# A change to a kernel

A Trainium2 kernel in raw Bass. Each change is traced through the code before it is run; then its result is given, and at the end why.

## The inputs

From the reference program:

~~~python
D_MODEL = 1024
BATCH = 1
SEQ = 256
DEPTH = 1
D_RNN = 1024
RNN_BLOCKS = 8
RNN_BW = D_RNN // RNN_BLOCKS
CONV_W = 4
LRU_C = 8.0
N_HEADS = 8
HEAD_DIM = 128
D_ATTN = N_HEADS * HEAD_DIM
MOBA_BLOCK = 256
MOBA_TOPK = 3
Q_CHUNK = 32
N_BRANCH = 2
D_FF = 2816
FFN_CONV_W = 3
D_IN = 2 * D_RNN + 3 * D_ATTN + N_BRANCH * D_MODEL
EPS = 1e-6
NEG = -1e30
ROPE_THETA = 10000.0
BLOCK = 128
HEAD_DIM_2 = 64
SWA_HEADS = 8
SWA_KV_HEADS = 2
SWA_GROUP = SWA_HEADS // SWA_KV_HEADS
WINDOW = 128
MLA_HEADS = 8
MLA_NOPE_DIM = 64
MLA_ROPE_DIM = 32
MLA_V_DIM = 64
MLA_QK_DIM = MLA_NOPE_DIM + MLA_ROPE_DIM
Q_LORA_RANK = 384
KV_LORA_RANK = 256
D_FF_2 = -(-8 * D_MODEL // (3 * 256)) * 256
IN_SIZES = [
    SWA_HEADS * HEAD_DIM_2,
    SWA_KV_HEADS * HEAD_DIM_2,
    SWA_KV_HEADS * HEAD_DIM_2,
    Q_LORA_RANK,
    KV_LORA_RANK,
    MLA_ROPE_DIM,
    D_MODEL,
    D_MODEL,
]
IN_WIDTH = int(sum(IN_SIZES))
IN_OFFSETS = [int(v) for v in np.cumsum(IN_SIZES)[:-1]]
def setup_inputs(seed=0):
    out = dict(first_inputs(seed))
    for name, value in second_inputs(seed + 1).items():
        if name != "x":
            out[name + "_2"] = value
    return out
def setup_inputs(seed=0):
    import zlib
    import numpy as np
    out = dict(_drawn_inputs(seed))
    spreads = {}
    factors = {'norm1_g': 6.286,
     'conv_b': 3.466,
     'b_r': 8.0,
     'b_i': 8.0,
     'q_norm_g': 8.0,
     'k_norm_g': 8.0,
     'norm2_g': 3.353,
     'ffn_conv_b': 8.0,
     'mix_norm_g_2': 8.0,
     'swa_sinks_2': 165.083,
     'q_norm_g_2': 8.0,
     'kv_norm_g_2': 8.0,
     'ffn_norm_g_2': 13.455,
     'final_norm_g_2': 23.969}
    for name, (base, spread) in spreads.items():
        noise = np.random.default_rng([zlib.crc32(name.encode()), seed]).standard_normal(out[name].shape)
        drawn = base * np.exp(spread * noise) if base else spread * noise
        out[name] = __import__('jax').numpy.asarray(drawn.astype(out[name].dtype))
    for name, factor in factors.items():
        out[name] = (out[name] * factor).astype(out[name].dtype)
    return out
~~~

## The kernel

This version passes the check below. Parts that the changes do not touch are left out, as marked.

~~~python
import numpy as np
import concourse.bass as bass
from concourse import mybir
from contextlib import ExitStack
P = 128
SEQ = 256
HALVES = SEQ // P
D = 1024
KD = D // P
FF = 2816
FT = FF // P
HEADS = 8
SLAB = 2048
WIDE = SLAB // KD
RING = 3
EPS = 1e-6
NEG = -1e30
KW = 4
FKW = 3
D_IN2 = 3488
SEQ_COLS = 1440
QLAT, KVLAT = 384, 256
OFF_KA, OFF_VA, OFF_QL, OFF_KVL, OFF_KR = 512, 640, 768, 1152, 1408
MLA_D, NOPE, ROPE, VD = 96, 64, 32, 64
PARAMS = ("norm1_g", "conv_w", "conv_b", "b_r", "b_i", "lru_lambda", "norm2_g", "mix_norm_g_2", "ffn_norm_g_2",
          "q_norm_g_2", "kv_norm_g_2", "q_norm_g", "k_norm_g", "ffn_conv_w", "ffn_conv_b")
PCOLS = (KD, KW * KD, KD, KD, KD, KD, KD, KD, KD, QLAT // P, KVLAT // P, 1, 1, FKW * FT, FT)
G1, CONVW, CONVB, BR, BI, LAM, G2, MIXG, FFNG, QLG, KVLG, QG, KG, FCONV, _ = (
    sum(PCOLS[:i]) for i in range(len(PCOLS)))
def slab_plan():
    plan = [("w_in", "cols", WIDE * i) for i in range(8)]
    plan += [("w_ri", "blocks", 0)]
    plan += [("w_in", "cols", WIDE * i) for i in range(8, 28)]
    plan += [(w, "cols", WIDE * i) for w in ("w_proj_rnn", "w_proj_attn", "w_out") for i in range(4)]
    ffn1 = len(plan)
    plan += [("ffn1", "loop", i) for i in range(3 * (FF // WIDE))]
    plan += [("w_in_2", "cols", WIDE * i) for i in range(6)]
    plan += [("w_in_2", "cols", SEQ_COLS + WIDE * i) for i in range(4)]
    plan += [("w_uq_2", "rows3", 0), ("w_uq_2", "rows3", QLAT), ("w_ukv_2", "rows2", 0)]
    plan += [("w_in_2", "cols", SEQ_COLS + WIDE * i) for i in range(4, 8)]
    plan += [("w_o_swa_2", "swa", 512 * i) for i in range(2)]
    plan += [("w_o_mla_2", "rows4", 512 * i) for i in range(2)]
    plan += [("w_out_2", "cols", WIDE * i) for i in range(4)]
    ffn2 = len(plan)
    plan += [("ffn2", "loop", i) for i in range(3 * (FF // WIDE))]
    return plan, ffn1, ffn2
PLAN, FFN1, FFN2 = slab_plan()
SLABS = len(PLAN)
STEPS = FF // WIDE
S_XR, S_G, S_RI, S_Q, S_K, S_V, S_GATE, S_PR, S_PA, S_OUT = 0, 4, 8, 9, 13, 17, 21, 29, 33, 37
S_RNN = S_Q + 3
S2_SEQ, S2_GA, S2_UQ, S2_UKV, S2_GB = FFN1 + 33, FFN1 + 39, FFN1 + 43, FFN1 + 45, FFN1 + 46
S2_OSWA, S2_OMLA, S2_OUT = FFN1 + 50, FFN1 + 52, FFN1 + 54
def group_plan():
    groups = []
    for s, (_, kind, _) in enumerate(PLAN):
        if kind == "loop":
            if s in (FFN1, FFN2):
                groups += [(s, i, "dve") for i in range(2 * STEPS)]
        elif kind == "blocks":
            groups += [(s, i, "act") for i in range(8)]
        elif S_Q <= s < S_GATE or S2_SEQ <= s < S2_GA:
            groups.append((s, 0, "act"))
        elif S2_UQ <= s < S2_UKV:
            groups += [(s, i, "act") for i in range(2)]
        elif s == S2_UKV:
            groups += [(s, i, ("dve", "act")[i % 2]) for i in range(4)]
        elif S2_OSWA <= s < S2_OUT:
            groups += [(s, i, "dve") for i in range(2)]
        else:
            groups.append((s, 0, "dve"))
    return groups
GROUPS = group_plan()
GROUP_OF = {(s, i): g for g, (s, i, _) in enumerate(GROUPS)}
def emptied(g):
    who = GROUPS[g][2]
    return who, sum(1 for x in GROUPS[:g + 1] if x[2] == who)
LAG_S, LAG_E, LAG_N, LAG_PT, LAG_PV = 1, 2, 3, 4, 5
def steps_at(s):
    if S_GATE <= s < S_PR + LAG_PV:
        return [s - S_GATE]
    if S2_GA <= s <= S2_OMLA:
        first = sum(STEPS_AT[:s - S2_GA])
        return [100 + first + i for i in range(STEPS_AT[s - S2_GA])]
    return []
STEPS_AT = [0, 2, 2, 1, 1, 1, 1, 2, 2, 2, 2, 2, 2, 1]
def early_att(s):
    return S_GATE < s < S_PA or S2_GA < s < S2_OUT
def late_cut(s):
    return S2_UQ <= s <= S2_UKV
def gate_of(s):
    if S2_GA <= s < S2_UQ:
        return s - S2_GA
    if S2_GB <= s < S2_OSWA:
        return s - S2_GB + S2_UQ - S2_GA
    return None
def unit_of(step):
    if 0 <= step < HEADS:
        return step
    if 100 <= step < 100 + 2 * HEADS:
        return step - 100 + HEADS
    return None
def program(nc, t):
    f32, f32r = mybir.dt.float32, mybir.dt.float32r
    ALU, ACT, AX = mybir.AluOpType, mybir.ActivationFunctionType, mybir.AxisListType.X
    with ExitStack() as ctx:
        def sb(name, shape, dt=f32):
            return ctx.enter_context(nc.sbuf_tensor(name, shape, dt))
        def sem(name):
            return ctx.enter_context(nc.semaphore(name))
# ... lines 111 to 114 left out
        X = sb("x_res", [P, KD, SEQ])
        XA = sb("xa", [P, SLAB])
        GG = sb("gg", [P, SLAB])
        VV = sb("vv", [P, SLAB])
        T0 = sb("gate0", [P, KD, SEQ])
        T1 = sb("gate1", [P, KD, SEQ])
        QK = sb("qk", [P, 2 * SLAB])
# ... lines 122 to 142 left out
        rstd_sq = sb("rstd_sq", [P, 2])
# ... lines 144 to 158 left out
        SQ = VV[:, :].rearrange("p (k n) -> p k n", k=KD)
# ... lines 160 to 165 left out
        v_s = VV[:, :].rearrange("p (h d) -> p h d", h=HALVES)
        rnn_t = pr[:, :, :].rearrange("p a n -> p (a n)")[:, 0:4 * SEQ].rearrange("p (a n) -> p a n", a=4)
        rnn_sq = sm[:, :, :].rearrange("p a n -> p (a n)")[:, 0:2 * SEQ].rearrange("p (a n) -> p a n", a=2)
        rope_t = T1[:, 0:4, :]
        def kv_parts(bank, h, c):
            src = bank[:, :].rearrange("p (n d) -> p n d", n=4)
            return ((kf[:, h, 4 * c:4 * c + 4, 0:NOPE], src[:, :, 0:NOPE]),
                    (vb[:, h, 4 * VD * c:4 * VD * c + 4 * VD].rearrange("p (n d) -> p n d", n=4), src[:, :, NOPE:P]))
        u2 = QK[:, 0:HALVES * SEQ_COLS].rearrange("p (h d) -> p h d", h=HALVES)
# ... lines 175 to 184 left out
        actf = QK[:, 2048:2560].rearrange("p (m n) -> p m n", m=2)
        act_parts = [tuple(a[:, 2 * i:2 * i + 2, :] for a in pairs[1]) for i in range(2)]
        fing = T0[:, 0:4, :].rearrange("p k n -> p (k n)")
        frow_g = QK[0:1, 3072:4096]
        outp = GG[:, :].rearrange("p (h d) -> p h d", h=HALVES)
        ps = [ctx.enter_context(nc.psum_tensor(f"ps{i}", [P, 512], f32)) for i in range(8)]
        PST, PSS, PSPT, PSPV, PSA, PSB = ps[2], (ps[3], ps[7]), (ps[4], ps[6]), ps[5], ps[6], ps[7]
        in_x = [sem("in_x0"), sem("in_x1")]
        in_par, in_misc, in_fing, out_done = sem("in_par"), sem("in_misc"), sem("in_fing"), sem("out_done")
        raw_in = [sem(f"raw_in{i}") for i in range(RING)]
        hi_ready, lo_ready, down_used = sem("hi_ready"), sem("lo_ready"), sem("down_used")
        group_done = sem("group_done")
        bank_free = {"act": sem("bank_free_act"), "dve": sem("bank_free_dve")}
# ... lines 198 to 209 left out
        qk_ss, qk_scaled, v_ready = sem("qk_ss"), sem("qk_scaled"), sem("v_ready")
# ... lines 211 to 223 left out
        U2_FREE = [emptied(GROUP_OF[(s, 0)])[1] for s in range(S2_SEQ, S2_GA)]
        POOL_MERGES = 2
        CQ_ROUND = ((0, 1), (2, 3), (4,))
# ... lines 227 to 240 left out
        def x_value(n, c):
            if n == 0:
                return in_x[c // 4], 16
            if n == 2:
                return x_ready, c // 2 + 1
            return bank_free["dve"], emptied(GROUP_OF[((S_OUT if n == 1 else S2_OUT) + c // 2, 0)])[1]
        def raw_value(s):
            return 32 * (s // RING + 1)
        @block.sync
        def _(sp_eng):
            e = sp_eng
            def halves(slot, src_of, view):
                for a in range(2):
                    e.dma_start(view[64 * a:64 * a + 64], src_of(a)).then_inc(raw_in[slot], 16)
            def load(s):
                name, kind, arg = PLAN[s]
                slot = s % RING
                if s >= RING:
                    e.wait_ge(lo_ready, s - RING + 1)
                r = raw[slot]
                if kind == "blocks":
                    for i, w in enumerate(("w_r", "w_i")):
                        e.dma_start(r[:, 1024 * i:1024 * i + 1024].rearrange("p (n d) -> p n d", n=8),
                                    t[w][0].rearrange("n c d -> c n d")).then_inc(raw_in[slot], 16)
                    return
                w = t[name][0]
                if kind == "cols":
                    width = min(WIDE, w.shape[1] - arg)
                    view = r[:, :].rearrange("p (k n) -> p k n", k=KD)[:, :, 0:width]
                    src = w.rearrange("(k a p) n -> a p k n", a=2, p=64)
                    halves(slot, lambda a: src[a][:, :, arg:arg + width], view)
                elif kind == "swa":
                    view = r[:, :].rearrange("p (k n) -> p k n", k=4)
# ... lines 274 to 280 left out
            def load_cols(s, slot, name, j, free=True):
                if free:
                    e.wait_ge(lo_ready, s - RING + 1)
                src = t[name][0].rearrange("(k a p) n -> a p k n", a=2, p=64)
                view = raw[slot][:, :].rearrange("p (k n) -> p k n", k=KD)
                halves(slot, lambda a: src[a][:, :, bass.ts(j, WIDE)], view)
            def load_down(s, slot, name, j):
                e.wait_ge(lo_ready, s - RING + 1)
                src = t[name][0].rearrange("(j k a p) n -> a p j k n", k=2, a=2, p=64)
                view = raw[slot][:, :].rearrange("p (k n) -> p k n", k=2)
                halves(slot, lambda a: src[a][:, j], view)
            def ffn(base, up, gate, down):
                load_cols(base, base % RING, up, 0)
                load_cols(base + 1, (base + 1) % RING, gate, 0)
                with e.Fori(1, STEPS) as j:
                    s = j * 3 + (base - 1)
                    load_cols(s, (base + 2) % RING, up, j)
                    load_cols(s + 1, base % RING, gate, j)
                    load_down(s + 2, (base + 1) % RING, down, j - 1)
                load_down(base + 3 * STEPS - 1, (base + 3 * STEPS - 1) % RING, down, STEPS - 1)
# ... lines 301 to 325 left out
        def _(e):
            count = [0]
            def link(ins):
                count[0] += 1
                ins.then_inc(act_step, 1)
                e.wait_ge(act_step, count[0])
            def hi(slot, raw_v, used):
                e.wait_ge(raw_in[slot], raw_v)
                if used:
                    e.wait_ge(*used)
                e.activation(whi[slot][:, :], raw[slot][:, :], ACT.Copy).then_inc(hi_ready, 1)
            def pre(s):
                if s < SLABS:
                    hi(s % RING, raw_value(s), used_value(s - RING) if s >= RING else None)
            def free_bank(ins):
                ins.then_inc(bank_free["act"], 1)
            def norm_hi(n, gains, h_dst, chunks):
                for c in chunks:
                    e.wait_ge(*x_value(n, c))
                    e.activation(h_dst[:, c, :], X[:, c, :], ACT.Copy, scale=gains[:, c:c + 1]).then_inc(h_hi, 1)
            def squares(n, i):
                e.activation(SQ[:, 2 * i:2 * i + 2, :], X[:, 2 * i:2 * i + 2, :], ACT.Square).then_inc(sq_ready, 1)
            def roots(n, seq):
                e.wait_ge(ssum, n + 1)
                if seq:
                    e.activation(root2[:, :], PSB[:, 0:2], ACT.Sqrt, bias=epst[:, :], scale=1.0 / D).then_inc(rms_root2, 1)
                e.activation(root[:, :], PSA[:, 0:SEQ], ACT.Sqrt, bias=epst[:, :], scale=1.0 / D).then_inc(rms_root, 1)
# ... lines 353 to 399 left out
            e.wait_ge(raw_in[0], raw_value(0))
            e.activation(whi[0][:, 0:SLAB // 2], raw[0][:, 0:SLAB // 2], ACT.Copy).then_inc(first_hi, 1)
            e.activation(whi[0][:, SLAB // 2:], raw[0][:, SLAB // 2:], ACT.Copy).then_inc(hi_ready, 1)
            e.wait_ge(in_par, 16)
            norm_hi(0, pcol[:, G1:G1 + KD], pairs[0][0], range(KD))
# ... lines 405 to 407 left out
            e.wait_ge(sp_in, 1)
            e.activation(sp[:, 1, :], sp[:, 0, :], ACT.Exp, scale=-1.0).then_inc(sp_exp, 1)
            pre(2)
            def xa_parts(s):
                e.wait_ge(xa_ready, s + 1)
                e.activation(pairs[1][0][:, 2 * s:2 * s + 2, :], xa[:, 2 * s:2 * s + 2, :], ACT.Copy).then_inc(xa_hi, 1)
            for s in range(S_XR, S_G):
                if s == S_XR:
                    roots(0, True)
                pre(s + 3)
                e.wait_ge(bank_free["dve"], s + 1)
                for m in range(2):
                    c = 2 * s + m
# ... lines 421 to 425 left out
            for s in range(S_G, S_RI):
# ... lines 427 to 429 left out
                if i == 0:
                    xa_parts(S_G - 1)
                e.wait_ge(bank_free["dve"], s + 1)
                e.activation(gg[:, 2 * i:2 * i + 2, :], gg[:, 2 * i:2 * i + 2, :], ACT.Gelu_apprx_tanh).then_inc(g_ready, 1)
            for i in range(8):
                g = GROUP_OF[(S_RI, i)]
                e.wait_ge(group_done, g + 1)
                for m in range(2):
                    blk = 2 * (i % 4) + m
# ... lines 439 to 441 left out
                free_bank(ins)
            e.wait_ge(bank_free["act"], 8)
            e.wait_ge(sp_ready, 1)
            pre(S_RI + 2)
            pre(S_RI + 3)
            def decays(chunks):
                for m in chunks:
                    e.activation(decay[:, m, :], T0[:, m, :], ACT.Exp, scale=sp[:, 2, m:m + 1], bias=sp[:, 2, m:m + 1])
                    e.activation(T0[:, m, :], T0[:, m, :], ACT.Tanh, scale=sp[:, 7, m:m + 1],
                                 bias=sp[:, 7, m:m + 1]).then_inc(t_ready, 1)
            def evac_qkv(s, dst, i):
                g = GROUP_OF[(s, 0)]
                e.wait_ge(group_done, g + 1)
                for h in range(HALVES):
                    ins = e.activation(dst[:, h, WIDE * i:WIDE * i + WIDE], ps[g % 2][:, 256 * h:256 * h + 256],
                                       ACT.Copy, scale=rstd_sq[:, h:h + 1])
                free_bank(ins)
                e.wait_ge(bank_free["act"], emptied(g)[1])
            def rnn_chunk(m):
                if m >= 2:
                    e.wait_ge(ya_ready, m - 1)
                e.activation(rnn_sq[:, m % 2, :], T0[:, m, :], ACT.Sqrt).then_inc(sqt_ready, 1)
            decays(range(2))
            e.wait_ge(rstd2_ready, 1)
            for s in range(S_Q, S_V):
                pre(s + 3)
                which, i = divmod(s - S_Q, 4)
                dst = (q_s, k_s)[which]
                evac_qkv(s, dst, i)
                for h in range(HALVES):
                    for hd in (2 * i, 2 * i + 1):
                        e.activation(junk[:, 0:P], dst[:, h, P * hd:P * hd + P], ACT.Square,
                                     accum_out=ssqk[:, which, h, hd:hd + 1]).then_inc(act_step, 1)
                        count[0] += 1
                        e.wait_ge(act_step, count[0])
                if s < S_RNN:
                    decays(range(2 + 2 * i, 4 + 2 * i))
                else:
                    e.wait_ge(t_ready, KD)
                    rnn_chunk(s - S_RNN)
            e.activation(rqk[:, :, :, :], ssqk[:, :, :, :], ACT.Sqrt, bias=epst[:, :], scale=1.0 / P).then_inc(qk_ss, 1)
            for s in range(S_V, S_GATE):
                pre(s + 3)
                e.wait_ge(ya_ready, 4 + s - S_V + 1)
                evac_qkv(s, v_s, s - S_V)
                if s - S_RNN < KD:
                    rnn_chunk(s - S_RNN)
            e.wait_ge(bank_free["act"], emptied(GROUP_OF[(S_GATE - 1, 0)])[1])
            def gate_tile(i):
                return (T0 if i < 4 else T1)[:, 2 * (i % 4):2 * (i % 4) + 2, :]
            def merge_parts(first, n0):
                def run(i):
                    e.wait_ge(merged, n0 + i + 1)
                    e.activation(pairs[0][0][:, 2 * i:2 * i + 2, :], T0[:, 2 * i:2 * i + 2, :],
                                 ACT.Copy).then_inc(m_hi, 1)
                return run
            e.wait_ge(ya_lo, KD)
            mp = merge_parts(S_PA, 0)
            for s in range(S_GATE, FFN1):
# ... lines 501 to 515 left out
                if s < S_PR:
                    i = s - S_GATE
                    e.wait_ge(bank_free["dve"], emptied(GROUP_OF[(s, 0)])[1])
                    e.activation(gate_tile(i), gate_tile(i), ACT.Tanh, scale=0.5).then_inc(gate_t, 1)
            def ffn(which, base, n0, func):
                g_up = GROUP_OF[(base, 0)]
                free0 = emptied(g_up)[1]
                def post(j, pre_a, pre_b, pre_c, last=False):
# ... lines 524 to 528 left out
                    else:
                        e.wait_ge(bank_free["dve"], j * 2 + (free0 + 1))
                    buf = cv if which == 1 else gt
                    e.activation(buf, buf, func).then_inc(f_glu, 1)
# ... lines 533 to 535 left out
                    if not last and not (isinstance(j, int) and j == 0):
                        e.wait_ge(down_used, j + n0 // STEPS * (STEPS - 1))
                    e.activation(act_parts[last][0], actf, ACT.Copy).then_inc(f_hi, 1)
                    if last:
                        pre_b()
# ... lines 541 to 543 left out
                def hi_at(j, off):
                    used = (down_used, j + n0 // STEPS * (STEPS - 1)) if off == 4 else (group_done, j * 2 + (g_up + off - 1))
                    hi((base + off) % RING, j * 32 + 32 * ((base + off) // RING + 1), used)
# ... lines 547 to 554 left out
            pre(S2_SEQ + 2)
            for s in range(S2_SEQ, S2_GA):
                pre(s + 3)
                if s == S2_SEQ:
                    roots(2, True)
                    e.wait_ge(rstd2_ready, 2)
                g = GROUP_OF[(s, 0)]
                i = s - S2_SEQ
                width = min(WIDE, SEQ_COLS - WIDE * i)
                e.wait_ge(group_done, g + 1)
                for h in range(HALVES):
                    ins = e.activation(u2[:, h, WIDE * i:WIDE * i + width], ps[g % 2][:, 256 * h:256 * h + width],
                                       ACT.Copy, scale=rstd_sq[:, h:h + 1])
                free_bank(ins)
            e.wait_ge(bank_free["act"], U2_FREE[5])
            for h in range(HALVES):
                link(e.activation(junk[:, 0:QLAT], u2[:, h, OFF_QL:OFF_QL + QLAT], ACT.Square,
                                  accum_out=ss2[:, 0, h:h + 1]))
                link(e.activation(junk[:, 0:KVLAT], u2[:, h, OFF_KVL:OFF_KVL + KVLAT], ACT.Square,
                                  accum_out=ss2[:, 1, h:h + 1]))
            e.activation(r2[:, 0, :], ss2[:, 0, :], ACT.Sqrt, bias=epst[:, :], scale=1.0 / QLAT)
            e.activation(r2[:, 1, :], ss2[:, 1, :], ACT.Sqrt, bias=epst[:, :], scale=1.0 / KVLAT).then_inc(cq_ss, 1)
            e.wait_ge(cq_r, 1)
            for h in range(HALVES):
# ... lines 579 to 584 left out
            def cq_parts(r):
                e.wait_ge(cq_T, r + 1)
                for c in CQ_ROUND[r]:
                    e.activation(pairs[1][0][:, c, :], (PSA, PSPT[0], PSA)[r][:, SEQ * (c % 2):SEQ * (c % 2) + SEQ],
                                 ACT.Copy, scale=pcol[:, QLG + c:QLG + c + 1]).then_inc(cq_hi, 1)
            for s in range(S2_GA, FFN2):
                steps = steps_at(s)
# ... lines 592 to 602 left out
                if S2_UQ <= s < S2_UKV:
                    for h in range(HALVES):
                        g = GROUP_OF[(s, h)]
                        e.wait_ge(group_done, g + 1)
                        i = s - S2_UQ
                        free_bank(e.activation(qbf[:, h, QLAT * i:QLAT * i + QLAT], ps[g % 2][:, 0:QLAT], ACT.Copy))
                if s == S2_UKV:
                    for i in (1, 3):
                        g = GROUP_OF[(s, i)]
                        e.wait_ge(group_done, g + 1)
                        for dst, src in kv_parts(ps[g % 2], i // 2, 1):
                            ins = e.activation(dst, src, ACT.Copy)
# ... lines 615 to 645 left out
        def _(e):
            count = [0]
            def link(ins):
                count[0] += 1
                ins.then_inc(dve_step, 1)
                e.wait_ge(dve_step, count[0])
            def lo(s, slot):
                e.wait_ge(hi_ready, s + 1)
                e.tensor_tensor(wlo[slot][:, :], raw[slot][:, :], whi[slot][:, :].bitcast(f32),
                                ALU.subtract).then_inc(lo_ready, 1)
            def pre(s):
                if s < SLABS:
                    lo(s, s % RING)
            def bc2(ap, n):
                return ap.unsqueeze(1).to_broadcast([P, n, SEQ])
            def norm_lo(n, gains, lo_dst, hi_src, chunks):
                for c in chunks:
                    e.wait_ge(*x_value(n, c))
                    e.wait_ge(h_hi, KD * n + c + 1)
                    e.scalar_tensor_tensor(lo_dst[:, c, :], X[:, c, :], gains[:, c:c + 1],
                                           hi_src[:, c, :].bitcast(f32), ALU.mult, ALU.subtract).then_inc(h_lo, 1)
            def inv(n, seq):
                if seq:
                    e.wait_ge(rms_root2, n // 2 + 1)
                    e.reciprocal(rstd_sq[:, :], root2[:, :]).then_inc(rstd2_ready, 1)
                e.wait_ge(rms_root, n + 1)
                e.reciprocal(rstd_bc[:, :], root[:, :]).then_inc(rstd_ready, 1)
                e.wait_ge(rstd_ready, n + 1)
            def normed(g, dst):
                e.wait_ge(group_done, g + 1)
                e.tensor_tensor(dst, ps[g % 2][:, :].rearrange("p (m n) -> p m n", m=2), bc2(rstd_bc[:, :], 2),
                                ALU.mult).then_inc(bank_free["dve"], 1)
# ... lines 678 to 773 left out
            def rnn_chunk(m):
                e.wait_ge(t_ready, m + 1)
                e.wait_ge(sqt_ready, m + 1)
                if m == 0:
                    e.wait_ge(g_ready, 4)
                if m >= 2:
                    e.wait_ge(ya_lo, m - 1)
                h, root_a, ya = rnn_t[:, 0, :], rnn_t[:, 1, :], rnn_t[:, 2 + m % 2, :]
                a, z = decay[:, m, :], T1[:, m, :]
                e.scalar_tensor_tensor(z, z, 1.0, xa[:, m, :], ALU.add, ALU.mult)
                link(e.scalar_tensor_tensor(root_a, a, 1.0, rnn_sq[:, m % 2, :], ALU.add, ALU.mult))
                link(e.tensor_tensor(z, z, root_a, ALU.mult))
                link(e.tensor_tensor_scan(h, a, z, 0.0, ALU.mult, ALU.add))
                e.scalar_tensor_tensor(ya, h, 0.5, gg[:, m, :], ALU.mult, ALU.mult).then_inc(ya_ready, 1)
# ... lines 788 to 801 left out
            def gate_tile(i):
                return (T0 if i < 4 else T1)[:, 2 * (i % 4):2 * (i % 4) + 2, :]
            def gate(s, i):
                normed(GROUP_OF[(s, 0)], gate_tile(i))
            def branch(g, tiles, dst):
                e.wait_ge(group_done, g + 1)
                e.scalar_tensor_tensor(dst[:, tiles, :], dst[:, tiles, :], 1.0,
                                       ps[g % 2][:, :].rearrange("p (m n) -> p m n", m=2),
                                       ALU.add, ALU.mult).then_inc(bank_free["dve"], 1)
                e.wait_ge(bank_free["dve"], emptied(g)[1])
            def nothing():
                pass
            def merge(i, n0, cut):
                tiles = slice(2 * i, 2 * i + 2)
                e.tensor_tensor(T0[:, tiles, :], T0[:, tiles, :], T1[:, tiles, :], ALU.add).then_inc(merged, 1)
                cut()
                if i >= POOL_MERGES:
                    e.wait_ge(m_hi, n0 + i + 1)
                    e.tensor_tensor(pairs[0][1][:, tiles, :], T0[:, tiles, :], pairs[0][0][:, tiles, :].bitcast(f32),
                                    ALU.subtract).then_inc(m_lo, 1)
            def residual(s, i):
                g = GROUP_OF[(s, 0)]
                e.wait_ge(group_done, g + 1)
                e.scalar_tensor_tensor(X[:, 2 * i:2 * i + 2, :], ps[g % 2][:, :].rearrange("p (m n) -> p m n", m=2),
                                       0.5, X[:, 2 * i:2 * i + 2, :], ALU.mult, ALU.add).then_inc(bank_free["dve"], 1)
# ... lines 827 to 856 left out
            def ffn(which, base, n0, n):
# ... lines 858 to 862 left out
                LINKS = 5
                state = [0]
                def llink(j, ins):
                    state[0] += 1
                    ins.then_inc(chain, 1)
                    e.wait_ge(chain, j * LINKS + state[0])
# ... lines 869 to 880 left out
                            def col(k):
                                c = j * 2 + (k * FT + m)
                                return fcol[:, bass.ds(c, 1)]
# ... lines 884 to 933 left out
            def cq_parts(r):
                e.wait_ge(cq_hi, (2, 4, 5)[r])
                for c in CQ_ROUND[r]:
                    e.scalar_tensor_tensor(pairs[1][1][:, c, :],
                                           (PSA, PSPT[0], PSA)[r][:, SEQ * (c % 2):SEQ * (c % 2) + SEQ],
                                           pcol[:, QLG + c:QLG + c + 1],
                                           pairs[1][0][:, c, :].bitcast(f32), ALU.mult,
                                           ALU.subtract).then_inc(cq_lo, 1)
            def kv_evac(i):
                g = GROUP_OF[(S2_UKV, i)]
                e.wait_ge(group_done, g + 1)
                for dst, src in kv_parts(ps[g % 2], i // 2, 0):
                    ins = e.tensor_copy(dst, src)
                ins.then_inc(bank_free["dve"], 1)
# ... lines 948 to 1002 left out
        def _(e):
            def fold(n):
                for i in range(1, 4):
                    e.wait_ge(sq_ready, 4 * n + i + 1)
                    if i > 1:
                        e.wait_ge(folded, 3 * n + i - 1)
                    e.tensor_tensor(SQ[:, 0:2, :], SQ[:, 0:2, :], SQ[:, 2 * i:2 * i + 2, :], ALU.add).then_inc(folded, 1)
                e.wait_ge(folded, 3 * n + 3)
                e.tensor_tensor(SQ[:, 0, :], SQ[:, 0, :], SQ[:, 1, :], ALU.add).then_inc(sq_fold, 1)
            fold(0)
            for s in range(S_XR, S_G):
                e.wait_ge(xa_hi, s + 1)
                e.tensor_tensor(pairs[1][1][:, 2 * s:2 * s + 2, :], xa[:, 2 * s:2 * s + 2, :],
                                pairs[1][0][:, 2 * s:2 * s + 2, :].bitcast(f32), ALU.subtract).then_inc(xa_lo, 1)
            e.wait_ge(group_done, GROUP_OF[(S_RI, 7)] + 1)
            for m in range(KD):
                ya = rnn_t[:, 2 + m % 2, :]
# ... lines 1020 to 1024 left out
            def merge_parts(n0):
                for i in range(POOL_MERGES):
                    tiles = slice(2 * i, 2 * i + 2)
                    e.wait_ge(m_hi, n0 + i + 1)
                    e.tensor_tensor(pairs[0][1][:, tiles, :], T0[:, tiles, :], pairs[0][0][:, tiles, :].bitcast(f32),
                                    ALU.subtract).then_inc(m_lo_pool, 1)
# ... lines 1031 to 1034 left out
            def link(ins):
                steps[0] += 1
                ins.then_inc(pool_step, 1)
                e.wait_ge(pool_step, steps[0])
            def rotate(src1, src2, dst1, dst2, cos, sin, n, w, done=None):
                def t3(i):
                    return rope_t[:, i, 0:n * w].rearrange("p (n w) -> p n w", n=n)
                c = cos.unsqueeze(1).to_broadcast([P, n, w])
                s_ = sin.unsqueeze(1).to_broadcast([P, n, w])
                e.tensor_tensor(t3(0), src1, c, ALU.mult)
                e.tensor_tensor(t3(1), src2, s_, ALU.mult)
                e.tensor_tensor(t3(2), src2, c, ALU.mult)
                link(e.tensor_tensor(t3(3), src1, s_, ALU.mult))
                link(e.tensor_tensor(dst1, t3(0), t3(1), ALU.subtract))
                ins = e.tensor_tensor(dst2, t3(2), t3(3), ALU.add)
                if done:
                    ins.then_inc(done, 1)
                    e.wait_ge(done, 1)
                else:
                    link(ins)
            e.wait_ge(in_misc, 16 * 7)
            for a in range(2):
                e.wait_ge(bank_free["act"], U2_FREE[a])
                for h in range(HALVES):
                    src = u2[:, h, 256 * a:256 * a + 256].rearrange("p (n d) -> p n d", n=4)
                    dst = q_r[:, h, :].rearrange("p (n b d) -> p b n d", b=2, d=64)[:, a]
                    rotate(src[:, :, 0:32], src[:, :, 32:64], dst[:, :, 0:32], dst[:, :, 32:64],
                           ropeA[:, 0, h, :], ropeA[:, 1, h, :], 4, 32)
            e.wait_ge(bank_free["act"], U2_FREE[2])
            for h in range(HALVES):
                src = u2[:, h, OFF_KA:OFF_KA + P].rearrange("p (n d) -> p n d", n=2)
                dst = k_r[:, h, :].rearrange("p (n d) -> p n d", n=2)
                rotate(src[:, :, 0:32], src[:, :, 32:64], dst[:, :, 0:32], dst[:, :, 32:64],
                       ropeA[:, 0, h, :], ropeA[:, 1, h, :], 2, 32, rope_q if h else None)
            e.wait_ge(bank_free["act"], U2_FREE[5])
            for h in range(HALVES):
                src = u2[:, h, OFF_KR:OFF_KR + ROPE].unsqueeze(1)
# ... lines 1072 to 1077 left out
            for i in range(2):
                for h in range(HALVES):
                    e.wait_ge(bank_free["act"], emptied(GROUP_OF[(S2_UQ + i, h)])[1])
                    src = qb[:, h, 4 * i:4 * i + 4]
                    rotate(src[:, :, 64:80], src[:, :, 80:96], src[:, :, 64:80], src[:, :, 80:96],
# ... lines 1083 to 1086 left out
        def _(e):
            def three(out, lhs, rhs, first, last):
                e.matmul(out, lhs[0], rhs[0], start=first, stop=False, skip_group_check=True)
                e.matmul(out, lhs[0], rhs[1], start=False, stop=False, skip_group_check=True)
                return e.matmul(out, lhs[1], rhs[0], start=False, stop=last, skip_group_check=True)
            def bank_ready(g):
                if g >= 2:
                    who, n = emptied(g - 2)
                    e.wait_ge(bank_free[who], n)
            def weights(slot, k, cols, width):
                return tuple(w[slot][:, width * k:width * (k + 1)][:, cols] for w in (whi, wlo))
            def always(k):
                pass
            def feature_tiles(out, slot, kk, width, act, tiles, k0=0, ready=always):
                for k in range(kk):
                    ready(k)
                    for n, (c, o) in enumerate(tiles):
                        ins = three(out[:, o:o + SEQ], weights(slot, k, slice(c, c + P), width),
                                    (act[0][:, k0 + k, :], act[1][:, k0 + k, :]), n == 0 and k == 0, k == kk - 1)
                return ins
            def positions(out, slot, kk, width, act, cols, halves_, k0=0, ready=always):
                for k in range(kk):
                    ready(k)
                    for n, (h, o) in enumerate(halves_):
                        ins = three(out[:, o:o + cols.stop - cols.start],
                                    tuple(a[:, k0 + k, P * h:P * h + P] for a in act),
                                    weights(slot, k, cols, width), n == 0 and k == 0, k == kk - 1)
                return ins
            def sums(n, seq):
                e.wait_ge(sq_fold, n + 1)
                e.wait_ge(consts, 1)
                if seq:
                    for h in range(HALVES):
                        e.matmul(PSB[:, h:h + 1], SQ[:, 0, P * h:P * h + P], ones[:, 0:1], start=True, stop=True,
                                 skip_group_check=True)
                e.matmul(PSA[:, 0:SEQ], ones[:, :], SQ[:, 0, :], start=True, stop=True).then_inc(ssum, 1)
            def att(step):
                kind_base = 0 if step < 100 else 100
                u = unit_of(step)
                if u is not None and not (8 <= u < 16 and u % 2):
                    n_t = t_count(u)
                    if n_t >= 2:
                        e.wait_ge(aTe, n_t - 1)
                    if u == 0:
                        e.wait_ge(qk_scaled, 1)
                    if u == 8:
                        e.wait_ge(rope_q, 1)
                    if u == 16:
                        e.wait_ge(mla_ready, 1)
                        e.wait_ge(rope_k, 1)
                        for i in (2, 3):
                            who, n = emptied(GROUP_OF[(S2_UKV, i)])
                            e.wait_ge(bank_free[who], n)
                    for h in range(HALVES):
                        for i in range(2):
# ... lines 1142 to 1188 left out
            def merge_ready(block, k):
                i = k // 2
                if i < POOL_MERGES:
                    e.wait_ge(m_lo_pool, POOL_MERGES * block + i + 1)
                else:
                    e.wait_ge(m_lo, (4 - POOL_MERGES) * block + i - POOL_MERGES + 1)
            def slab(s, act, layout="feature", ready=always, hook=None):
                if s:
                    e.wait_ge(lo_ready, s + 1)
                else:
                    e.wait_ge(first_lo, 1)
                slot = s % RING
                kind = PLAN[s][1]
                n = sum(1 for x in GROUPS if x[0] == s)
                for i in range(n):
                    g = GROUP_OF[(s, i)]
                    bank_ready(g)
                    out = ps[g % 2]
                    steps = steps_at(s)
                    def at(k, steps=steps, i=i):
                        places = [(0, 0), (0, 4) if n == 1 else (1, 0)]
                        for place, step in zip(places, steps):
                            if place == (i, k):
                                att(step)
                        if hook and (i, k) == (0, 6 if s == S2_SEQ + 1 else 4):
                            hook()
                        if s == 0 and k == KD // 2:
                            e.wait_ge(lo_ready, 1)
                        ready(k)
# ... lines 1218 to 1223 left out
                    elif layout == "feature" and kind == "cols":
                        ins = feature_tiles(out, slot, KD, WIDE, act, [(0, 0), (P, SEQ)], ready=at)
                    elif layout == "feature":
                        k0 = 4 if s >= S2_OMLA else 0
                        ins = feature_tiles(out, slot, 4, 512, act, [(2 * P * i, 0), (2 * P * i + P, SEQ)], k0=k0,
                                            ready=at)
                    elif kind == "cols":
                        width = min(WIDE, t[PLAN[s][0]].shape[2] - PLAN[s][2])
                        if s == S2_GA - 1:
                            width = SEQ_COLS - PLAN[s][2]
                        ins = positions(out, slot, KD, WIDE, act, slice(0, width), [(0, 0), (1, 256)],
                                        ready=at)
                    elif kind == "rows3":
                        ins = positions(out, slot, 3, QLAT, act, slice(0, QLAT), [(i, 0)], ready=at)
                    else:
                        h, c = divmod(i, 2)
                        ins = positions(out, slot, 2, 1024, act, slice(512 * c, 512 * c + 512), [(h, 0)], k0=3,
                                        ready=at)
                    ins.then_inc(group_done, 1)
            for s in range(S_XR, FFN1):
                if s == S_RI:
# ... lines 1245 to 1249 left out
                ready = {
                    S_XR: lambda k: e.wait_ge(h_lo, k + 1),
                    S_PR: lambda k: e.wait_ge(ya_lo, k + 1),
                    S_PA: lambda k: e.wait_ge(aL, k + 1),
                    S_OUT: lambda k: merge_ready(0, k),
                }.get(s, always)
# ... lines 1256 to 1259 left out
            def final_gains():
                e.wait_ge(in_fing, 16)
                e.wait_ge(bank_free["dve"], emptied(GROUP_OF[(FFN2, 2 * STEPS - 1)])[1])
                for c in range(2):
                    ins = e.matmul(ps[c][:, :], ones[0:1, :], frow_g[:, 512 * c:512 * c + 512], start=True, stop=True)
                ins.then_inc(fin_T, 1)
            def ffn(which, base, n, n0):
# ... lines 1267 to 1269 left out
                def residual():
# ... lines 1271 to 1275 left out
                    else:
                        for c in range(KD):
                            e.wait_ge(*x_value(n, c))
                            for h in range(HALVES):
                                e.matmul(ps[2 + 2 * h + c // 4][:, P * (c % 4):P * (c % 4) + P],
                                         X[:, c, P * h:P * h + P], ident[:, :], start=(c % 4 == 0), stop=False,
                                         skip_group_check=True)
                def wide(j, s, slot, i, free, ready=always):
                    e.wait_ge(lo_ready, s + 1)
                    free()
                    feature_tiles(ps[(g_up + i) % 2], slot, KD, WIDE, act, [(0, 0), (P, SEQ)],
                                  ready=ready).then_inc(group_done, 1)
                def down(j, s, slot, last=False):
                    e.wait_ge(lo_ready, s + 1)
# ... lines 1290 to 1326 left out
            def cq_transposes(r):
                e.wait_ge(cq_s, 1)
                if r == 2:
                    e.wait_ge(cq_lo, 4)
                for c in CQ_ROUND[r]:
                    for h in range(HALVES):
                        o = SEQ * (c % 2) + P * h
                        ins = e.transpose((PSA, PSPT[0], PSA)[r][:, o:o + P],
                                          u2[:, h, OFF_QL + P * c:OFF_QL + P * c + P], ident[:, :])
                ins.then_inc(cq_T, 1)
# ... lines 1337 to 1351 left out
def t_count(u):
    return u + 1 if u < 8 else 8 + (u - 8) // 2 + 1 if u < 16 else 12 + u - 16 + 1
def tbuf(u):
    return (t_count(u) - 1) % 2
def last_reader_of_tbuf(u):
    n = t_count(u) - 2
    return max(v for v in range(24) if t_count(v) == n) + 1
def swa_head(u):
    return (u - 8) // 2 + 4 * ((u - 8) % 2)
def yb_place(u):
    if u < 8:
        return slice(0, P), u
    b = u % 2
    return slice(64 * b, 64 * b + 64), (u - 8) // 2
_INS = ['w_in', 'w_r', 'w_i', 'w_proj_rnn', 'w_proj_attn', 'w_out', 'w_up', 'w_gate', 'w_down', 'w_in_2',
        'swa_sinks_2', 'w_uq_2', 'w_ukv_2', 'w_o_swa_2', 'w_o_mla_2', 'w_out_2', 'w_gate_2', 'w_up_2',
        'w_down_2', 'final_norm_g_2']
def feature_columns(a):
    return np.asarray(a).reshape(-1, P).T
def constants():
    q = np.arange(P)[:, None]
    k = np.arange(P)[None, :]
    causal = np.where(k <= q, 0.0, NEG)
    before = np.where(k > q, 0.0, NEG)
    masks = np.stack([np.concatenate([causal, 0 * causal, causal], 1),
                      np.concatenate([causal, before, causal], 1)], 1).astype(np.float32)
    def rope(dim):
        inv = np.float32(10000.0) ** (-np.arange(0, dim, 2, dtype=np.float32) / np.float32(dim))
        ang = np.arange(SEQ, dtype=np.float32)[:, None] * inv.astype(np.float32)[None, :]
        return np.stack([np.cos(ang), np.sin(ang)]).astype(np.float32)
    return {"ident": np.eye(P, dtype=np.float32), "masks": masks, "rope_a": rope(64), "rope_b": rope(32)}
def kernel(**inputs):
# ... lines 1384 to 1391 left out
    for name, a in given.items():
        arrays[f"in_{name}"] = a
        t[name] = nc.dram_tensor(f"in_{name}", a.shape, mybir.dt.from_np(a.dtype), kind="ExternalInput").ap()
    t["final_norm_g"] = t["final_norm_g_2"]
    t["out"] = nc.dram_tensor("out", (1, SEQ, D), mybir.dt.float32, kind="ExternalOutput").ap()
# ... lines 1397 to 1400 left out
~~~

## The check

Each version is built for the chip and then run in the instruction-level simulator with its race detector on. The run must end, and the outputs must be finite and agree with the reference within bounds. A version can fail by a data race, a semaphore race, a deadlock, NaN or inf, wrong values, a read of memory that it has not written, or a refusal by the build. The simulator fills memory that was never written with NaN and refuses most reads of bytes that still belong to an earlier tile.

## Change 1, to the kernel above

~~~diff
--- before.py
+++ after.py
@@ -30,11 +30,12 @@
 def slab_plan():
     plan = [("w_in", "cols", WIDE * i) for i in range(8)]
     plan += [("w_ri", "blocks", 0)]
-    plan += [("w_in", "cols", WIDE * i) for i in range(8, 28)]
+    plan += [("w_in", "strip", (2 * WIDE * (4 + i // 2), i % 2)) for i in range(12)]
+    plan += [("w_in", "cols", WIDE * i) for i in range(20, 28)]
     plan += [(w, "cols", WIDE * i) for w in ("w_proj_rnn", "w_proj_attn", "w_out") for i in range(4)]
     ffn1 = len(plan)
     plan += [("ffn1", "loop", i) for i in range(3 * (FF // WIDE))]
-    plan += [("w_in_2", "cols", WIDE * i) for i in range(6)]
+    plan += [("w_in_2", "strip", (2 * WIDE * (i // 2), i % 2)) for i in range(6)]
     plan += [("w_in_2", "cols", SEQ_COLS + WIDE * i) for i in range(4)]
     plan += [("w_uq_2", "rows3", 0), ("w_uq_2", "rows3", QLAT), ("w_ukv_2", "rows2", 0)]
     plan += [("w_in_2", "cols", SEQ_COLS + WIDE * i) for i in range(4, 8)]
@@ -51,6 +52,14 @@
 S_RNN = S_Q + 3
 S2_SEQ, S2_GA, S2_UQ, S2_UKV, S2_GB = FFN1 + 33, FFN1 + 39, FFN1 + 43, FFN1 + 45, FFN1 + 46
 S2_OSWA, S2_OMLA, S2_OUT = FFN1 + 50, FFN1 + 52, FFN1 + 54
+def strip_width(s):
+    return SEQ_COLS - 4 * WIDE if S2_GA - 2 <= s < S2_GA else 2 * WIDE
+def strip_of(s):
+    if S_Q <= s < S_GATE:
+        return (s - S_Q) // 2
+    if S2_SEQ <= s < S2_GA:
+        return (s - S2_SEQ) // 2
+    return None
 def group_plan():
     groups = []
     for s, (_, kind, _) in enumerate(PLAN):
@@ -188,6 +197,8 @@
         frow_g = QK[0:1, 3072:4096]
         outp = GG[:, :].rearrange("p (h d) -> p h d", h=HALVES)
         ps = [ctx.enter_context(nc.psum_tensor(f"ps{i}", [P, 512], f32)) for i in range(8)]
+        def strip_banks(strip):
+            return (ps[2], ps[3]) if strip % 2 == 0 else (ps[4], ps[5])
         PST, PSS, PSPT, PSPV, PSA, PSB = ps[2], (ps[3], ps[7]), (ps[4], ps[6]), ps[5], ps[6], ps[7]
         in_x = [sem("in_x0"), sem("in_x1")]
         in_par, in_misc, in_fing, out_done = sem("in_par"), sem("in_misc"), sem("in_fing"), sem("out_done")
@@ -264,7 +275,13 @@
                                     t[w][0].rearrange("n c d -> c n d")).then_inc(raw_in[slot], 16)
                     return
                 w = t[name][0]
-                if kind == "cols":
+                if kind == "strip":
+                    col, half = arg
+                    width = strip_width(s)
+                    view = r[:, 0:4 * width].rearrange("p (k n) -> p k n", k=4)
+                    src = w.rearrange("(b k a p) n -> b a p k n", b=2, a=2, p=64)[half]
+                    halves(slot, lambda a: src[a][:, :, col:col + width], view)
+                elif kind == "cols":
                     width = min(WIDE, w.shape[1] - arg)
                     view = r[:, :].rearrange("p (k n) -> p k n", k=KD)[:, :, 0:width]
                     src = w.rearrange("(k a p) n -> a p k n", a=2, p=64)
@@ -449,13 +466,13 @@
                     e.activation(decay[:, m, :], T0[:, m, :], ACT.Exp, scale=sp[:, 2, m:m + 1], bias=sp[:, 2, m:m + 1])
                     e.activation(T0[:, m, :], T0[:, m, :], ACT.Tanh, scale=sp[:, 7, m:m + 1],
                                  bias=sp[:, 7, m:m + 1]).then_inc(t_ready, 1)
-            def evac_qkv(s, dst, i):
+            def evac_strip(s, dst, col):
                 g = GROUP_OF[(s, 0)]
+                width = strip_width(s)
                 e.wait_ge(group_done, g + 1)
-                for h in range(HALVES):
-                    ins = e.activation(dst[:, h, WIDE * i:WIDE * i + WIDE], ps[g % 2][:, 256 * h:256 * h + 256],
-                                       ACT.Copy, scale=rstd_sq[:, h:h + 1])
-                free_bank(ins)
+                for h, bank in enumerate(strip_banks(strip_of(s))):
+                    free_bank(e.activation(dst[:, h, col:col + width], bank[:, 0:width], ACT.Copy,
+                                           scale=rstd_sq[:, h:h + 1]))
                 e.wait_ge(bank_free["act"], emptied(g)[1])
             def rnn_chunk(m):
                 if m >= 2:
@@ -467,9 +484,10 @@
                 pre(s + 3)
                 which, i = divmod(s - S_Q, 4)
                 dst = (q_s, k_s)[which]
-                evac_qkv(s, dst, i)
+                if i % 2:
+                    evac_strip(s, dst, 256 * (i - 1))
                 for h in range(HALVES):
-                    for hd in (2 * i, 2 * i + 1):
+                    for hd in range(2 * i - 2, 2 * i + 2) if i % 2 else ():
                         e.activation(junk[:, 0:P], dst[:, h, P * hd:P * hd + P], ACT.Square,
                                      accum_out=ssqk[:, which, h, hd:hd + 1]).then_inc(act_step, 1)
                         count[0] += 1
@@ -483,7 +501,8 @@
             for s in range(S_V, S_GATE):
                 pre(s + 3)
                 e.wait_ge(ya_ready, 4 + s - S_V + 1)
-                evac_qkv(s, v_s, s - S_V)
+                if (s - S_V) % 2:
+                    evac_strip(s, v_s, 256 * (s - S_V - 1))
                 if s - S_RNN < KD:
                     rnn_chunk(s - S_RNN)
             e.wait_ge(bank_free["act"], emptied(GROUP_OF[(S_GATE - 1, 0)])[1])
@@ -558,14 +577,8 @@
                 if s == S2_SEQ:
                     roots(2, True)
                     e.wait_ge(rstd2_ready, 2)
-                g = GROUP_OF[(s, 0)]
-                i = s - S2_SEQ
-                width = min(WIDE, SEQ_COLS - WIDE * i)
-                e.wait_ge(group_done, g + 1)
-                for h in range(HALVES):
-                    ins = e.activation(u2[:, h, WIDE * i:WIDE * i + width], ps[g % 2][:, 256 * h:256 * h + width],
-                                       ACT.Copy, scale=rstd_sq[:, h:h + 1])
-                free_bank(ins)
+                if (s - S2_SEQ) % 2:
+                    evac_strip(s, u2, WIDE * (s - S2_SEQ - 1))
             e.wait_ge(bank_free["act"], U2_FREE[5])
             for h in range(HALVES):
                 link(e.activation(junk[:, 0:QLAT], u2[:, h, OFF_QL:OFF_QL + QLAT], ACT.Square,
@@ -1054,13 +1067,13 @@
                     link(ins)
             e.wait_ge(in_misc, 16 * 7)
             for a in range(2):
-                e.wait_ge(bank_free["act"], U2_FREE[a])
+                e.wait_ge(bank_free["act"], U2_FREE[1])
                 for h in range(HALVES):
                     src = u2[:, h, 256 * a:256 * a + 256].rearrange("p (n d) -> p n d", n=4)
                     dst = q_r[:, h, :].rearrange("p (n b d) -> p b n d", b=2, d=64)[:, a]
                     rotate(src[:, :, 0:32], src[:, :, 32:64], dst[:, :, 0:32], dst[:, :, 32:64],
                            ropeA[:, 0, h, :], ropeA[:, 1, h, :], 4, 32)
-            e.wait_ge(bank_free["act"], U2_FREE[2])
+            e.wait_ge(bank_free["act"], U2_FREE[3])
             for h in range(HALVES):
                 src = u2[:, h, OFF_KA:OFF_KA + P].rearrange("p (n d) -> p n d", n=2)
                 dst = k_r[:, h, :].rearrange("p (n d) -> p n d", n=2)
@@ -1090,7 +1103,11 @@
                 e.matmul(out, lhs[0], rhs[1], start=False, stop=False, skip_group_check=True)
                 return e.matmul(out, lhs[1], rhs[0], start=False, stop=last, skip_group_check=True)
             def bank_ready(g):
-                if g >= 2:
+                if GROUPS[g][0] in (S_GATE, S_GATE + 1):
+                    e.wait_ge(bank_free["act"], emptied(GROUP_OF[(S_RI, 6 + GROUPS[g][0] - S_GATE)])[1])
+                elif GROUPS[g][0] in (S2_GA, S2_GA + 1):
+                    e.wait_ge(bank_free["dve"], emptied(GROUP_OF[(FFN1, 2 * STEPS - 2 + GROUPS[g][0] - S2_GA)])[1])
+                elif g >= 2:
                     who, n = emptied(g - 2)
                     e.wait_ge(bank_free[who], n)
             def weights(slot, k, cols, width):
@@ -1112,6 +1129,18 @@
                                     tuple(a[:, k0 + k, P * h:P * h + P] for a in act),
                                     weights(slot, k, cols, width), n == 0 and k == 0, k == kk - 1)
                 return ins
+            def strips(s, act, ready):
+                strip, half = strip_of(s), PLAN[s][2][1]
+                width = strip_width(s)
+                if half == 0 and strip >= 2:
+                    e.wait_ge(bank_free["act"], emptied(GROUP_OF[(s - 3, 0)])[1])
+                for k in range(4):
+                    ready(4 * half + k)
+                    for h, out in enumerate(strip_banks(strip)):
+                        ins = three(out[:, 0:width], tuple(a[:, 4 * half + k, P * h:P * h + P] for a in act),
+                                    weights(s % RING, k, slice(0, width), width), k == 0 and half == 0,
+                                    k == 3 and half == 1)
+                ins.then_inc(group_done, 1)
             def sums(n, seq):
                 e.wait_ge(sq_fold, n + 1)
                 e.wait_ge(consts, 1)
@@ -1199,6 +1228,9 @@
                     e.wait_ge(first_lo, 1)
                 slot = s % RING
                 kind = PLAN[s][1]
+                if kind == "strip":
+                    strips(s, act, lambda k: (hook() if hook and k % 4 == 2 else None, ready(k)))
+                    return
                 n = sum(1 for x in GROUPS if x[0] == s)
                 for i in range(n):
                     g = GROUP_OF[(s, i)]
@@ -1227,12 +1259,6 @@
                         k0 = 4 if s >= S2_OMLA else 0
                         ins = feature_tiles(out, slot, 4, 512, act, [(2 * P * i, 0), (2 * P * i + P, SEQ)], k0=k0,
                                             ready=at)
-                    elif kind == "cols":
-                        width = min(WIDE, t[PLAN[s][0]].shape[2] - PLAN[s][2])
-                        if s == S2_GA - 1:
-                            width = SEQ_COLS - PLAN[s][2]
-                        ins = positions(out, slot, KD, WIDE, act, slice(0, width), [(0, 0), (1, 256)],
-                                        ready=at)
                     elif kind == "rows3":
                         ins = positions(out, slot, 3, QLAT, act, slice(0, QLAT), [(i, 0)], ready=at)
                     else:
~~~

### Trace

1. The hunks, in order.
 - `slab_plan`: twelve `w_in` slabs (S_Q=9 to 20) and six `w_in_2` slabs (S2_SEQ to S2_GA-1) become "strip", each holding four K chunks of a wide column range.
 - `strip_width`, `strip_of`: widths 512 and 416, strip numbers.
 - `strip_banks`: even strips use ps[2], ps[3]; odd strips use ps[4], ps[5].
 - `load`: a strip branch writing raw[slot].
 - `evac_strip` replaces `evac_qkv`: two `bank_free["act"]` increments per strip.
 - Q/K, V and u2 loops: evacuation on odd slabs only.
 - Pool: waits move to U2_FREE[1] and U2_FREE[3].
 - `bank_ready`: new cases for S_GATE, S_GATE+1, S2_GA, S2_GA+1.
 - `strips` on PE, an early return in `slab`, and the positions "cols" branch removed.

2. Plan columns. For `w_in`, i=0 gives column 2*256*4=2048, i=6 gives 3584 and i=11 gives 4608; plain slabs resume at 20*256=5120. For `w_in_2` the columns are 0, 512, 1024, the last of width 1440-1024=416. The plan keeps 12 and 6 entries, so slab numbers stand. Coverage is exact.

3. Load. `"(b k a p) n -> b a p k n"` with b=2, a=2, p=64 gives k=4, and `[half]` picks rows 512*half onward. The view is `r[:, 0:4 * width]`: 2048 columns, or 1664 for 416. Two DMAs add 32 to `raw_in`, as `raw_value` expects. `weights(..., width)` slices width*k to width*(k+1), at most 2048. The layout agrees. At width 416 the full-slot split also touches 384 older columns, written by earlier loads.

4. Matmul shape. The output is `out[:, 0:width]`, 512 fp32, exactly one 2 KiB bank, the limit the Trainium skill's PSUM page sets for one matmul. `start` is set only at half 0, k 0, separately for each bank, so half 1 adds to half 0. No other group opens in those banks between the two halves in the printed strip code. Accumulation is sound.

5. Counts. `group_done` gets one increment per slab, as before. `bank_free["act"]` is 8 after the block gates; strip 0 adds 2, giving 10 = `emptied` of S_Q+1. Strip 5 ends at 20, which is `emptied(GROUP_OF[(S_GATE-1,0)])`. The counts line up.

6. Evacuation columns. Q: i=1 gives 0, i=3 gives 512; heads `range(2*i-2, 2*i+2)` are 0..3 and 4..7, after the wait inside `evac_strip`. V: 0 and 512. u2: 0, 512, 1024. The pool's 0:512 lies in strip 0 (U2_FREE[1]); OFF_KA 512:640 lies in strip 1 (U2_FREE[3]); OFF_KR 1408 lies in strip 2 (U2_FREE[5]). These reads are ordered.

7. Reuse among strips. Strip 2 half 0 waits `emptied(GROUP_OF[(s - 3, 0)])`; with s=S_Q+4 that is S_Q+1, strip 0's second slab. For strip 5, s-3=S_Q+7, the end of strip 3. Both banks are free by then.

8. Parity for the gate slabs. S_GATE is group 8+8+12=28, bank ps[0]; its predecessor there is (S_RI,6), group 14. S2_GA follows 22 FFN groups and 6 strip groups, and (FFN1, 20) has the same parity. So ps[0] and ps[1] are guarded. These cases also drop the old wait on ACT's last evacuations: formerly S_GATE waited for group 26, slab S_GATE-2.

9. Is that lost wait needed for ps[2]? `steps_at(S_GATE)` is [0], placed at (0,0), so `att(0)` runs before the first k of S_GATE; PST is ps[2]. Strip 4 (first half of V) is also in ps[2]. The printed waits are `qk_scaled`, fed after `qk_ss`, which ACT raises before the V loop, and `lo_ready` of S_GATE, whose `pre(s + 3)` runs on ACT at s=S_V+1, ahead of `evac_strip` there. Neither printed wait orders that evacuation. DVE's position of `qk_scaled` and of that `lo` against `rnn_chunk(6)`, whose `sqt_ready` follows the evacuation, is left out and might order it.

10. The second block. Strip 2 (1024:1440) sits in ps[2], ps[3], evacuated at s=S2_GA-1. Step 100 comes at S2_GA+1, place (0,0), because STEPS_AT[0]=0 and STEPS_AT[1]=2. It waits `rope_q`, which the pool raises after U2_FREE[3], not [5], and an `aTe` count of 8 for t_count(8)=9. Slab S2_GA+1 is split by ACT at s=S2_GA-2, ahead of strip 2's evacuation. The old `bank_ready` waited for S2_GA-1's evacuation through g-2; the new one waits only for FFN1's `bank_free["dve"]`. On the printed lines, nothing keeps transposes into ps[2] behind ACT's read of ps[2]. A `cq_transposes` hook at S2_GA would do so through `cq_s`, raised in left-out ACT lines; the hook placement is also left out. The Trainium skill's PSUM page treats TensorE and ScalarE touching one bank and quadrant together as a collision.

11. Activations of the second block. Formerly slab S2_SEQ called `ready(k)` for k=0..7, so later slabs needed none. Now S2_SEQ reads chunks 0..3 and S2_SEQ+1 is the first reader of chunks 4..7. Does S2_SEQ+1 receive an `h_lo` wait? The printed first-block dictionary keys such a wait to a single slab, S_XR. The second block's call is left out and the diff does not change it. If keyed to S2_SEQ alone, chunks 4..7 of the low part are guarded only by `lo_ready` of S2_SEQ+1, whose place on DVE relative to `norm_lo` is not printed.

12. Entry of the second block into ps[2] and ps[3]. `strips` has no bank wait for strips 0 and 1. `x_value(2,c)` gives `x_ready` c//2+1, so an `h_lo` wait for chunk 0 names only the first pair directly. FFN1's down banks and DVE order are left out; no finding is rested on this.

13. Hooks. `k % 4 == 2` fires once per slab, at k=2 or 6; S2_SEQ+1 has half 1, so k=6 as before. `roots(2, True)` waits `ssum`, and ACT's earlier `pre(S2_SEQ+3)` needs only slab S2_SEQ done on PE. No cycle appears.

14. Weighing. Layout, shapes and counts agree. The weak places are orderings dropped with the old structure: attention's first transposes into ps[2] behind strip 4 and strip 2, and the first reads of chunks 4..7. The printed lines leave the step-10 access unordered; left-out lines could still close it. A data race on a PSUM bank is the likeliest failure; if the version passes, the riskiest access is that transpose, closed by a `cq_s` wait earlier on PE. The forecast is a race.

Verdict before the run: it fails with a data race (chance of passing: 35 in 100).

### Result

The version failed with a data race.

~~~text
PsumBankConflict: PSUM bank conflict (core 0): PE WRITE(ps2) and the earlier Activation READ(ps2) both use PSUM bank 2, partitions 0-31, and nothing orders them: the earlier instruction is Activation instruction #135 and engine PE is only synchronized with Activation instructions through #134.
Prior Instruction I-632 : ACT Activation wait:S[group_done]>=26 out=[dt.float32@vv_set:[[2048, 128], [1, 512]]] in=[dt.float32@ps2_set:[[512, 128], [1, 512]], 0, dt.float32@rstd_sq_set:[[2, 128], [1, 1]], 0] func=ActivationFunctionType.Copy  update:S[bank_free_act]++1
Current Instruction I-3609 :  PE Matmult wait:S[qk_scaled]>=1 out=[dt.float32@ps2_set:[[512, 128], [1, 128]]] in=[dt.float32@ident_set:[[128, 128], [1, 128]], dt.float32@qk_set:[[4096, 128], [1, 128]]] start_tensor_calc=True stop_tensor_calc=True is_transpose=True tile_size=(128, 128) tile_position=(0, 0) 
~~~

## Trying a fix

Step 9: PE I-3609 is `att(0)` in S_GATE; ACT I-632 (#135, `group_done`>=26) evacuates strip 4 from ps2. `bank_ready` must wait for 18 frees. Steps 10 to 12 give the same slip: ps2 behind strip 2, low chunks 4 to 7, likely FFN1's banks.

~~~diff
--- before.py
+++ after.py
@@ -1105,7 +1105,8 @@
             def bank_ready(g):
                 if GROUPS[g][0] in (S_GATE, S_GATE + 1):
-                    e.wait_ge(bank_free["act"], emptied(GROUP_OF[(S_RI, 6 + GROUPS[g][0] - S_GATE)])[1])
+                    e.wait_ge(bank_free["act"], emptied(GROUP_OF[(2 * GROUPS[g][0] - S_GATE - 3, 0)])[1])
                 elif GROUPS[g][0] in (S2_GA, S2_GA + 1):
                     e.wait_ge(bank_free["dve"], emptied(GROUP_OF[(FFN1, 2 * STEPS - 2 + GROUPS[g][0] - S2_GA)])[1])
+                    e.wait_ge(bank_free["act"], emptied(GROUP_OF[(2 * GROUPS[g][0] - S2_GA - 3, 0)])[1])
                 elif g >= 2:
                     who, n = emptied(g - 2)
@@ -1132,4 +1133,6 @@
             def strips(s, act, ready):
                 strip, half = strip_of(s), PLAN[s][2][1]
+                if s == S2_SEQ:
+                    e.wait_ge(x_ready, KD // 2)
                 width = strip_width(s)
                 if half == 0 and strip >= 2:
@@ -1137,4 +1140,6 @@
                 for k in range(4):
                     ready(4 * half + k)
+                    if s == S2_SEQ + 1:
+                        e.wait_ge(h_lo, 2 * KD + 4 + k + 1)
                     for h, out in enumerate(strip_banks(strip)):
                         ins = three(out[:, 0:width], tuple(a[:, 4 * half + k, P * h:P * h + P] for a in act),
~~~

S_GATE now waits for 18 frees, past strip 4, and S_GATE+1 for 20. S2_GA and S2_GA+1 wait for strips 1 and 2 in the same way, so both transposes into ps2 follow ACT's reads. The counts come no later than the old waits, so no cycle is expected. The `h_lo` value assumes eight increments for each norm, as `h_hi` has; a different left-out count could deadlock, and another hidden race remains possible. Chance of passing: 77 in 100.

The patched version passed the check.

The run confirms that the added waits together end the race without deadlock; the patched version was not run on a chip. The wait for 18 cures it; whether the added waits at S_GATE+1 and S2_GA are needed is not shown. "Must wait" holds of PE, not of `bank_ready`: `att` could wait. Steps 11 and 12 do not "give the same slip": step 11 asks about reads of activations and leaves them open, and step 12 rests no finding. The `x_ready` and `h_lo` waits guess at left-out lines; neither was tested alone.

## Why change 1 failed

PE's first write to a bank must be ordered after ACT's last read of it; the Trainium skill's PSUM page calls TensorE and ScalarE on one bank and quadrant at once a collision. Before the change, Q, K and V were drained from `ps[g % 2]`, so these reads never touched ps2. The change drains strip 4, the first half of V, from ps2 and lets `bank_ready` for S_GATE wait only for the drain of group 14, so `att(0)`'s transpose into ps2 is not held behind the drain of strip 4. A run on a chip can go wrong: nothing keeps the write from overlapping the read or overwriting undrained V.

The trace in hindsight. The forecast was right. Step 9 decided it, and the message settles its open doubt that left-out DVE lines might order the drain; they do not. Step 10 found the same missing order in the second block; the patched version has a wait there, but whether that race occurs without it is not shown. Steps 11 and 12 rested on left-out lines; the patched version adds waits there too, so its pass does not tell whether those places were at fault.

To carry over. When accumulators move into PSUM banks that a later phase already uses, check that the later phase's first write is ordered after the last drain of each such bank, especially where the same change loosens a bank wait.
